# A change to a kernel

A Trainium2 kernel in raw Bass. Each change is traced through the code before it is run; then its result is given, and at the end why.

## The inputs

From the reference program:

~~~python
D_MODEL = 1024
BATCH = 1
SEQ = 512
DEPTH = 1
DEC_BATCH = 1
DEC_SEQ = 32
PAST_LEN = 128
CHUNK = 64
N_HEADS = D_MODEL // 128
HEAD_DIM = 64
V_DIM = 2 * HEAD_DIM
QK_WIDTH = N_HEADS * 2 * HEAD_DIM
V_WIDTH = N_HEADS * V_DIM
ROT_DIM = HEAD_DIM // 4
ROPE_THETA = 500000.0
ATTN_SCALE = HEAD_DIM ** -0.5
Q_BLOCK = 128
POOL_WINDOWS = (2, 4, 8, 16)
N_POOL_GROUPS = 4
POOL_WIDTH = D_MODEL // 2
POOL_GROUP_DIM = POOL_WIDTH // N_POOL_GROUPS
POOL_BUF = max(POOL_WINDOWS) - 1
N_EXPERT_GROUPS = 4
EXPERTS_PER_GROUP = 4
N_EXPERTS = N_EXPERT_GROUPS * EXPERTS_PER_GROUP
EXPERT_TOP_K = 2
EXPERT_HIDDEN = D_MODEL // 2
IN_WIDTH = POOL_WIDTH + 2 * QK_WIDTH + V_WIDTH + 2 * D_MODEL
IN_SPLITS = (POOL_WIDTH, POOL_WIDTH + QK_WIDTH, POOL_WIDTH + 2 * QK_WIDTH, POOL_WIDTH + 2 * QK_WIDTH + V_WIDTH)
RMS_EPS = 1e-6
kernel_name = 'hybrid_pool_diffattn_hiermoe_stream_step'
~~~

The reference program's inputs, by name, type and shape:

~~~text
x_prompt: float32 [1, 512, 1024]
x_sample: float32 [1, 32, 1024]
cache_k: float32 [1, 1, 128, 8, 128]
cache_v: float32 [1, 1, 128, 8, 128]
state_pool: float32 [1, 1, 15, 512]
norm_mix_g: float32 [1, 1024]
w_in: float32 [1, 1024, 5632]
b_gate: float32 [1, 2048]
lambda_q1: float32 [1, 64]
lambda_k1: float32 [1, 64]
lambda_q2: float32 [1, 64]
lambda_k2: float32 [1, 64]
subln_g: float32 [1, 128]
pool_w: float32 [1, 4, 128, 128]
pool_scale: float32 [1, 512]
w_pool_branch: float32 [1, 512, 1024]
w_attn_branch: float32 [1, 1024, 1024]
w_out: float32 [1, 1024, 1024]
norm_ffn_g: float32 [1, 1024]
w_router_group: float32 [1, 1024, 4]
b_router_group: float32 [1, 4]
w_router_expert: float32 [1, 4, 1024, 4]
b_router_expert: float32 [1, 4, 4]
w_expert_gate: float32 [1, 16, 1024, 512]
w_expert_up: float32 [1, 16, 1024, 512]
w_expert_down: float32 [1, 16, 512, 1024]
final_norm_g: float32 [1024]
~~~

## The kernel

This version passes the check below. Parts that the changes do not touch are left out, as marked.

~~~python
import math
from contextlib import ExitStack
import concourse.bass as bass
import numpy as np
from concourse import mybir
F32 = mybir.dt.float32
F32R = mybir.dt.float32r
I32 = mybir.dt.int32
ALU = mybir.AluOpType
ACT = mybir.ActivationFunctionType
AX = mybir.AxisListType
P = 128
D = 1024
KD = D // P
SEQ, DEC, PAST = 512, 32, 128
TOK = SEQ + DEC
HALF = TOK // 2
NT = 5
LAST = P - DEC
HEADS, HD, CHUNK = 8, 64, 64
ORDER = (0, 1, 2, 4, 3)
POOLW, NG, GD, BUF = 512, 4, 128, 15
# ... lines 23 to 40 left out
RA, S, RM = 4, 4, 24
C_ID, C_COS, C_SIN, C_INV, C_TRI, C_ONE = 0, 128, 288, 448, 508, 636
C_IOTA, C_VAL, C_LIST, C_STEP, C_TILE, C_NONE, C_SLOT, C_W = (
# ... lines 44 to 72 left out
def build(nc, a, o):
    base0 = nc.sbuf_base
    base0 = (base0 + 63) // 64 * 64
    K = 1024
    ends = [0]
    def at(name, off, shape, dt=F32):
        n = int(np.prod(shape[1:])) * 4
        ends[0] = max(ends[0], off + n)
        return nc.alloc_sbuf_tensor_at(name, shape, dt, offset=base0 + off)
# ... lines 82 to 89 left out
    with ExitStack() as ctx:
        sem = lambda n: ctx.enter_context(nc.semaphore(n))
# ... lines 92 to 95 left out
        cst = small("cst", [P, C_W])
# ... lines 97 to 105 left out
        rsx = small("rsx", [P, NT])
# ... lines 107 to 119 left out
        ydn = at("ydn", 98 * K + 128, [P, 2], I32)
        wgh = at("wgh", 98 * K, [P, NT, 2], F32R)
        wgl = at("wgl", 98 * K + 64, [P, NT, 2])
# ... lines 123 to 133 left out
        qh = hr("qh", [P, TOK], F32R)
        ql = hr("ql", [P, TOK], F32R)
        kh = hr("kh", [P, SEQ], F32R)
        kl = hr("kl", [P, SEQ], F32R)
# ... lines 138 to 144 left out
        dec = at("dec", 94 * K, [P, 2 * DEC * (KD + 1)], F32R)
# ... lines 146 to 148 left out
        sq = r0("sq", [P, 2, D])
        xn = r0("xn", [P, 2, D])
        r1 = region(HR)
        dd = r1("dd", [P, NG, TOK])
        ddh = r1("ddh", [P, NG, TOK], F32R)
        ddl = r1("ddl", [P, NG, TOK], F32R)
        B1 = r1("B1", [P, NG, UW])
        r2 = region(HR)
        mh = r2("mh", [P, KD, TOK], F32R)
        ml = r2("ml", [P, KD, TOK], F32R)
        rsq = at("rsq", r2.pos[0], [P, D])
        gt = r2("gt", [P, 2, TOK])
# ... lines 161 to 166 left out
        xg = r3("xg", [P, 2, D])
        xh = r3("xh", [P, KD, P], F32R)
        xl = r3("xl", [P, KD, P], F32R)
        slot_hot = at("slot_hot", r3.pos[0], [P, 2, NT, P], F32R)
# ... lines 171 to 174 left out
        item_w = at("item_w", r3.pos[0], [P, 2, 2, NT, TILE_COLS * EXPERTS], F32R)
        yb = r3("yb", [P, 2, D])
        oht = r3("oht", [P, 2, NT, EXPERTS])
        assert r3.pos[0] <= 99 * K, r3.pos[0]
        att = at("att", 99 * K, [P, NT, HEADS, P])
        r4 = region(100 * K + 512)
        plh = r4("plh", [P, NG, TOK], F32R)
        pll = r4("pll", [P, NG, TOK], F32R)
        hTh = at("hTh", 119 * K, [P, KD, TOK], F32R)
        hTl = at("hTl", 136 * K, [P, KD, TOK], F32R)
        mA = at("mA", 153 * K, [P, KD, TOK])
        U = at("U", 153 * K, [P, NG, UW])
        B2 = at("B2", 162 * K, [P, NG - 1, UW])
        gate = at("gate", 170 * K, [P, KD, TOK])
        rawA = at("rawA", 187 * K, [P, RA, SLOT])
        rawM = at("rawM", 99 * K, [P, RM, SLOT])
# ... lines 191 to 202 left out
        woh = [at(f"woh{i}", o * K, [P, 2, SLOT], F32R) for i, o in enumerate((99, 119))]
        wol = [at(f"wol{i}", o * K, [P, 2, SLOT], F32R) for i, o in enumerate((107, 127))]
        hb = at("hb", 187 * K, [P, 2, D])
        item_hot = at("item_hot", 195 * K, [P, 2, NT, TILE_COLS, EXPERTS], F32R)
        fy = at("fy", 99 * K, [P, NT, D])
        ob = at("ob", 139 * K, [P, NT, D])
# ... lines 209 to 214 stand in the diff
        ckv = at("ckv", 203 * K + 3584, [P, 2, P])
        stt = at("stt", 116 * K, [16, POOLW])
        pst = at("pst", 203 * K, [P, 2, POOLW])
        assert ends[0] + base0 <= nc.sbuf_usable_end, (ends[0], base0, nc.sbuf_usable_end)
# ... lines 219 to 225 stand in the diff
        dch, ach = sem("dve_chain"), sem("act_chain")
        ms_done, rt_done, xn_done, xt_mm, xt_hi, xt_lo = (sem(n) for n in (
            "ms_done", "root_done", "xn_done", "xt_mm", "xt_hi", "xt_lo"))
        st_in, st_mm, st_ev, pad_done = sem("state_in"), sem("state_mm"), sem("state_ev"), sem("pad_done")
        last_mm, ws_act, ws_dve, pool_done, dh_done, dl_done = (sem(n) for n in (
            "last_mm", "ws_act", "ws_dve", "pool_done", "pool_hi", "pool_lo"))
        out_done, lam_s, lam_e, lam_done = sem("out_done"), sem("lam_sums"), sem("lam_exp"), sem("lam_done")
        acc_mm, acc_ev, rope_done, vhi_done, vlo_done, ckv_in, kv_out = (sem(n) for n in (
            "acc_mm", "acc_ev", "rope_done", "vhi_done", "vlo_done", "ckv_in", "kv_out"))
        tr_mm, tr_hi, tr_lo, sc_mm, nb_done, exp_done, am_done, ta_mm, ath_done, atl_done, av_mm, av_ev = (
            sem(n) for n in ("tr_mm", "tr_hi", "tr_lo", "sc_mm", "nb_done", "exp_done", "am_done", "ta_mm",
                             "ath_done", "atl_done", "av_mm", "av_ev"))
        sq_done, cl_done, an_done, at_mm, at_hi, at_lo = sem("sq_done"), sem("clamp_done"), sem("an_done"), sem("at_mm"), sem("at_hi"), sem("at_lo")
        ab_sum, ab_hi, ab_lo, o_mm, o_ev = (sem(n) for n in (
            "ab_sum", "ab_hi", "ab_lo", "o_mm", "o_ev"))
        gb_in, h2_done, h2_mm, h2_ev, lg_mm, gd_done, ge_done, sel_done, pos_mm, hot_done, ls_mm, id_done, xg_clear = (
            sem(n) for n in ("gain_in", "h2_done", "h2_mm", "h2_ev", "lg_mm", "gd_done", "ge_done",
                             "sel_done", "pos_mm", "hot_done", "list_mm", "id_done", "xg_clear"))
        eps_done, warm_chain, dec_done = sem("eps_done"), sem("warm_chain"), sem("dec_done")
        cum_done, gb_mm, gb_ev, gate_done = sem("cum_done"), sem("gate_mm"), sem("gate_ev"), sem("gate_done")
        sp_go, pl_mm, pa_half, part_mm = sem("sp_go"), sem("pool_map"), sem("pool_branch_half"), sem("gate_part")
        m_raw = [sem(f"m_raw{i}") for i in range(RM)]
        m_hi, m_lo, m_mm, p_go, xg_mm, xg_hi, xg_lo = (sem(n) for n in (
            "m_hi", "m_lo", "m_mm", "pool_go", "xg_mm", "xg_hi", "xg_lo"))
        si_done, hid_done, hid_mm, hid_hi, hid_lo, y_ev = (sem(n) for n in (
            "silu_done", "hid_done", "hid_mm", "hid_hi", "hid_lo", "y_ev"))
        g_in = [sem(f"gather_in{i}") for i in range(2)]
        y_out = [sem(f"y_out{i}") for i in range(2)]
        Y0 = (3 * 16, 2 * 16)
        EXTRA = (ROWS - EXPERTS) // 2
# ... lines 256 to 262 stand in the diff
        y15_sum, rs15, y15_done = sem("last_sum"), sem("last_scale"), sem("last_done")
        g_ch, s_ch = sem("gather_copy"), sem("scatter_copy")
        id_m = cst[:, C_ID:C_ID + P]
        col = lambda t: slice(P * t, P * t + P) if t < 4 else slice(TOK - P, TOK)
# ... lines 267 to 269 left out
        ws, jobs = [], []
        def job(stage, i, views):
            jobs.append((stage, i, list(range(len(ws), len(ws) + len(views)))))
            ws.extend(views)
        for i in range(2):
            job("u", i, [columns(w_in, 256 * i, 4 * q) for q in range(2)])
        for i in range(4):
            job("gA", i, [columns(w_in, GATE0 + 256 * i, 4 * q) for q in range(2)])
            if i == 2:
                job("pl", 1, [a["pool_w"][0].rearrange("g c e -> c g e")])
                jobs.insert(len(jobs) - 2, ("pl", 0, [len(ws) - 1]))
# ... lines 281 to 284 left out
        H0 = len(ws)
# ... lines 286 to 289 left out
        LAST_ROWS, MAP = (next(j for j, (s, i, _) in enumerate(jobs) if (s, i) == v) for v in (("last", 0), ("pl", 1)))
        act_jobs = [j for j, (s, _, _) in enumerate(jobs) if s != "pA"]
        dve_jobs = [j for j, (s, _, _) in enumerate(jobs) if s in ("pl", "pA")]
# ... lines 293 to 298 left out
            return slice(PLACE[t], PLACE[t] + (P * (t + 1) if t < 4 else 2 * P))
        FINAL = (4, 0, 1, 2, 3)
        AT_BANKS = (4, 6, 4, 6, 4)
        TOKEN_PARTS = (slice(0, 2 * P), slice(2 * P, TOK))
        LAST_TILE = ORDER[-1]
        HALVES = (slice(0, HD), slice(HD, P))
        X_BANKS, FIRST_SPLITS = (4, 0, 6, 2, 4), (-1, 0, 1, 2, 3)
        U_CUT = 2 * P
        U_HALVES = (slice(0, U_CUT), slice(U_CUT, TOK))
        IDLE = (3, 2, 24, 8, 5, 0, 9)
        FIRST = EXPERTS - TAIL
        def words(n):
            if n < H0:
                return 512 if n == jobs[MAP][2][0] else SLOT
            return WH if n < GB0 else SLOT
        def later_source(n):
            if n < AB0:
                m, q = divmod(n - GB0, 2)
                return columns(w_in, GATE0 + D + 256 * m, 4 * q)
# ... lines 318 to 322 left out
        def head_source(h, k):
            return w_in[P * k:P * (k + 1), Q0:Q0 + 3 * D].rearrange(
# ... lines 325 to 339 left out
                return wh[:, sl, :], wl[:, sl, :]
            return woh[m][:, q - 2, :], wol[m][:, q - 2, :]
        block = ctx.enter_context(nc.Block())
# ... lines 343 to 358 stand in the diff
            sp.dma_start(bg[:], a["b_gate"][0].rearrange("(c p) -> p c", p=P), allow_slow_non_contiguous=True).then_inc(w_small, 16)
            sp.dma_start(psc[:], a["pool_scale"][0].rearrange("(c p) -> p c", p=P), allow_slow_non_contiguous=True).then_inc(w_small, 16)
            sp.dma_start(sbg[:], a["subln_g"][0].rearrange("(p c) -> p c", c=1)).then_inc(w_small, 16)
            for i, n in enumerate(("lambda_q1", "lambda_k1", "lambda_q2", "lambda_k2")):
                sp.dma_start(lamv[:, i, :], a[n][0].partition_broadcast(P)).then_inc(w_small, 16)
            sp.dma_start(wr[:, :, 0:EG], a["w_router_group"][0].rearrange("(k p) g -> p k g", p=P)).then_inc(w_small, 16)
            for g in range(EG):
                sp.dma_start(wr[:, :, EG + EPG * g:EG + EPG * (g + 1)],
                             a["w_router_expert"][0, g].rearrange("(k p) e -> p k e", p=P)).then_inc(w_small, 16)
            sp.dma_start(gk[:], a["norm_ffn_g"][0].rearrange("(k p) -> p k", p=P), allow_slow_non_contiguous=True).then_inc(w_small, 16)
            sp.dma_start(rb[:, 0:EG], a["b_router_group"][0].partition_broadcast(P)).then_inc(w_small, 16)
            sp.dma_start(rb[:, EG:20], a["b_router_expert"][0].rearrange("g e -> (g e)").partition_broadcast(P)).then_inc(w_small, 16)
            for n in range(4, H0):
                load(n, ws[n])
                if n == H0 - 1:
                    sp.wait_ge(ws_act, count(act_jobs, LAST_ROWS))
                    for k, dst in enumerate((o["new_pool_prompt"], o["new_pool_sample"])):
                        sp.dma_start(dst[0, 0], pst[P - BUF:P, k, :]).then_inc(out_done, 16)
            def load_head(n, h, q):
                sp.wait_ge(lo_done, n - RA + 1)
                sp.sem_inc(sp_go, 1)
# ... lines 380 to 388 left out
            def head_loads(h):
                g = h - 1
                for q in range(4):
                    n = H0 + 4 * h + 4 + q
                    if isinstance(h, int) and h == HEADS - 1:
                        load(n, later_source(n))
                    else:
                        load_head(n, h + 1, q)
                    if q == 0:
# ... lines 398 to 400 left out
                        sp.sem_inc(sp_go, 1)
                        for k in range(2):
                            sp.dma_start(ckv[:, k, :], a[("cache_k", "cache_v")[k]][0, 0, :, g + 1, :]).then_inc(ckv_in, 16)
            def head_out(g):
                sp.wait_ge(rope_done, g + 1)
                sp.sem_inc(sp_go, 1)
                for j, (dp, ds) in enumerate(((new_k, new_ks), (new_v, new_vs))):
                    c = slice(P * (j + 1), P * (j + 2))
                    sp.dma_start(dp[:, g, :].rearrange("(t p) c -> p t c", p=P), qkv[:, 0:4, c]).then_inc(kv_out, 16)
                    sp.dma_start(ds[:, g, :], qkv[LAST:P, 4, c]).then_inc(kv_out, 16)
# ... lines 411 to 417 left out
            for n in range(GB0 + 4, O0):
                src = later_source(n)
                load(n, src)
            sp.wait_ge(an_done, 1)
            sp.dma_start(gb[:], a["norm_ffn_g"][0].partition_broadcast(P)).then_inc(gb_in, 16)
# ... lines 423 to 434 left out
            for n in range(O0, NCH):
                load(n, later_source(n))
# ... lines 437 to 443 left out
            def start_sums(i):
                t = ORDER[i]
                sp.wait_ge(o_ev, NT + i + 1)
                dst, r = (acc_rows[t * P:(t + 1) * P], slice(0, P)) if t < 4 else (acc_rows[SEQ:TOK], slice(LAST, P))
# ... lines 448 to 461 left out
            sp.dma_start(gb[:], a["final_norm_g"].partition_broadcast(P)).then_inc(gb_in, 16)
            def next_load(slot, e, c, n):
                sp.wait_ge(m_lo, n - RM + 1)
                sp.sem_inc(sp_go, 1)
# ... lines 466 to 475 left out
                    for par in range(2):
                        for c in range(12):
                            next_load(12 * par + c, first + par, c, 12 * EXPERTS + 24 * eh + 12 * par + c)
# ... lines 479 to 487 stand in the diff
                sp.dma_start(dst, ob[r, t, :]).then_inc(f_out, 16)
            sp.wait_ge(f_out, 16 * 2)
            sp.wait_ge(f_late, 16 * 3)
# ... lines 491 to 493 left out
        def _(pool):
            def gather(i, par, c=None):
# ... lines 496 to 498 left out
                pool.sem_inc(p_go, 1)
                fetch(par, idn[:, par:par + 1])
            def fetch(par, rows):
                pool.indirect_dma_start(xg[:, par, :], None, h2d[:, :], bass.IndirectOffsetOnAxis(ap=rows, axis=0),
                                        bounds_check=TOK - 1, oob_is_err=False).then_inc(g_in[par], 16)
            def scatter(i, ip, par, c=None):
# ... lines 505 to 507 left out
                pool.sem_inc(p_go, 1)
                pool.wait_ge(y_ev, 2 * i + 3)
                pool.sem_inc(p_go, 1)
                pool.wait_ge(y_out[1 - par], 16 * ip + Y0[1 - par] + 16 * par)
                pool.sem_inc(p_go, 1)
                pool.indirect_dma_start(acc_rows[:, :], bass.IndirectOffsetOnAxis(ap=ydn[:, par:par + 1], axis=0),
                                        yb[:, par, :], None, bounds_check=TOK - 1, oob_is_err=False,
                                        compute_op=ALU.add).then_inc(y_out[par], 16)
            for i, t in enumerate(ORDER):
# ... lines 517 to 522 left out
                else:
                    pool.dma_start(h2d[SEQ:TOK], hb[LAST:P, i % 2, :]).then_inc(y_out[i % 2], 16)
# ... lines 525 to 534 left out
            def pair(ip, ahead=None):
                for par in range(2):
# ... lines 537 to 539 left out
                    pool.sem_inc(p_go, 1)
# ... lines 541 to 550 left out
            pool.sem_inc(p_go, 1)
            scatter(2 * ip, ip, 0, ROWS - 2)
            pool.wait_ge(y_out[0], 16 * ip + Y0[0] + 16)
            pool.sem_inc(p_go, 1)
            pool.indirect_dma_start(xg[:, 0, :], None, acc_rows[:, :],
                                    bass.IndirectOffsetOnAxis(ap=idi[:, ROWS - 1:ROWS], axis=0),
                                    bounds_check=TOK - 1, oob_is_err=False).then_inc(g_in[0], 16)
            def late_rows(j):
                t = FINAL[j]
                pool.wait_ge(f_done, j + 1)
                pool.indirect_dma_start(o["y_prompt"][0], bass.IndirectOffsetOnAxis(ap=kept[:, ORDER.index(t):ORDER.index(t) + 1], axis=0),
                                        ob[:, t, :], None, bounds_check=SEQ - 1, oob_is_err=False).then_inc(f_late, 16)
# ... lines 563 to 566 left out
            pool.indirect_dma_start(o["y_prompt"][0], bass.IndirectOffsetOnAxis(ap=idi[:, ROWS - 1:ROWS], axis=0),
                                    yb[:, 0, :], None, bounds_check=SEQ - 1, oob_is_err=False).then_inc(y_out[1], 16)
# ... lines 569 to 573 left out
        def _(act):
# ... lines 575 to 592 left out
            def split_to(n):
                while split[0] <= n:
                    hi(split[0])
                    split[0] += 1
            def root(rows, t, scratch, done, src=x):
                roots[0] += 1
                nc.scalar.activation(scratch, src[rows, t, :], ACT.Square, accum_out=rsx[rows, t:t + 1]).then_inc(ach, 1)
                act.wait_ge(ach, roots[0])
                nc.scalar.activation(rsx[rows, t:t + 1], rsx[rows, t:t + 1], ACT.Sqrt, scale=1.0 / D,
                                     bias=eps[rows]).then_inc(done, 1)
            roots, every, warms = [0], slice(0, P), [0]
            def warm(function):
                warms[0] += 1
# ... lines 606 to 617 stand in the diff
                b, n0, c0 = X_BANKS[t], P if t < 4 else DEC, P * t
                v = ps[:, b:b + 2, :].rearrange("p b (k n) -> p b k n", k=4)[:, :, :, P - n0:P]
                if t == 4:
                    nc.scalar.activation(dec_hi.rearrange("p (b k) n -> p b k n", b=2), v, ACT.Copy)
                nc.scalar.activation(hTh[:, :, c0:c0 + n0].rearrange("p (b k) n -> p b k n", b=2), v,
                                     ACT.Copy).then_inc(xt_hi, 1)
            mean_square(0)
            mean_square(1)
            for t in range(NT):
                if t + 2 < NT:
                    mean_square(t + 2)
                rows_hi(t)
                split_to(FIRST_SPLITS[t])
            act.wait_ge(st_mm, 1)
            act.wait_ge(pad_done, 1)
            nc.scalar.activation(U[:, :, BUF + SEQ:US], ps[:, 6, :].rearrange("p (g n) -> p g n", g=4)[:, :, 0:BUF],
                                 ACT.Copy).then_inc(st_ev, 1)
            act.wait_ge(lam_s, 1)
            nc.scalar.activation(lame[:], lame[:], ACT.Exp).then_inc(lam_e, 1)
            act.wait_ge(w_small, 15 * 16)
            for j, (stage, i, chunks) in enumerate(jobs):
                if chunks:
                    split_to(min(chunks[-1] + (0 if (stage, i) == ("pl", 0) else 3), H0 + 2))
# ... lines 641 to 650 left out
                if stage == "u":
                    early, late = (ps[:, b + 2 * h:b + 2 * h + 2, :] for h in range(2))
                    n1 = SEQ - U_CUT
                    nc.scalar.activation(U[:, 2 * i:2 * i + 2, BUF:BUF + U_CUT], early[:, :, 0:U_CUT], ACT.Copy)
                    nc.scalar.activation(U[:, 2 * i:2 * i + 2, BUF + U_CUT:BUF + SEQ], late[:, :, 0:n1], ACT.Copy)
# ... lines 656 to 695 left out
            def output(g, i):
                for c, t in enumerate(GROUPS[i]):
# ... lines 698 to 707 left out
            def exponentials(g, i):
# ... lines 709 to 712 left out
                for m in range(2):
                    act.wait_ge(nb_done, 2 * NGR * g + 2 * i + m + 1)
                    for c, t in enumerate(GROUPS[i]):
# ... lines 716 to 719 left out
            def attend(g, nxt, early=None, last=False):
# ... lines 721 to 728 left out
                nc.scalar.activation(qh[:, 0:SEQ], ps[:, 5, :], ACT.Copy)
                nc.scalar.activation(kh[:], ps[:, 6, :], ACT.Copy).then_inc(tr_hi, 1)
                act.wait_ge(tr_mm, 2 * g + 2)
                nc.scalar.activation(qh[:, SEQ:TOK], ps[:, 7, LAST:P], ACT.Copy)
# ... lines 733 to 768 left out
            act.sem_inc(sq_done, NT)
# ... lines 770 to 818 left out
            for t in range(NT):
# ... lines 820 to 825 left out
                nc.scalar.activation(hTh[:, :, c0:c0 + n0].rearrange("p (b k) n -> p b k n", b=2), v,
                                     ACT.Copy, scale=sbg[:, 0:1]).then_inc(at_hi, 1)
            split_to(AB0 + 3)
# ... lines 829 to 832 left out
            for m in range(4):
                split_to(AB0 + 2 * m + (4 if m < 3 else 5))
# ... lines 835 to 837 left out
            nc.scalar.activation(decm_hi, mA[:, :, SEQ:TOK], ACT.Copy).then_inc(ab_hi, 1)
            split_to(NCH - 1)
# ... lines 840 to 847 left out
            for s in range(2 * NT):
# ... lines 849 to 852 left out
                nc.scalar.activation(rsq[:, 512 * (s % 2):512 * (s % 2) + 512], x[:, t, hs], ACT.Square, scale=D ** -0.5,
# ... lines 854 to 861 left out
                if m:
                    act.wait_ge(ach, roots[0])
                    act.wait_ge(eps_added, 1)
                    nc.scalar.activation(rsx[:, i:i + 1], ssx[:, t, 1:2], ACT.Sqrt, bias=ssx[:, t, 0:1]).then_inc(rt_done, 1)
# ... lines 866 to 876 left out
            def rows_hi(i, par):
                act.wait_ge(xg_mm, i + 2)
                nc.scalar.activation(xh[:].rearrange("p (b k) n -> p b k n", b=2),
                                     ps[:, 2:4, :].rearrange("p b (k n) -> p b k n", k=4), ACT.Copy).then_inc(xg_hi, 1)
            def item(ip, par, row=None, final=False):
# ... lines 882 to 908 left out
                rows_hi(i + 1, 1 - par)
# ... lines 910 to 917 left out
            act.sem_inc(y_ev, 1)
# ... lines 919 to 924 left out
            def finish(ip):
                item(ip, 0, ROWS - 2)
                item(ip, 1, final=True)
                squared = {}
# ... lines 929 to 935 stand in the diff
                def final_root(j):
                    t = FINAL[j]
                    r = every if t < 4 else slice(LAST, P)
                    act.wait_ge(ach, squared[j])
                    nc.scalar.activation(rsx[r, t:t + 1], rsx[r, t:t + 1], ACT.Sqrt, scale=1.0 / D, bias=eps[r]).then_inc(f_rt, 1)
# ... lines 941 to 958 left out
                nc.scalar.activation(root15[:], sum15[:, 1:2], ACT.Sqrt, scale=1.0 / D, bias=sum15[:, 0:1]).then_inc(f_rt, 1)
# ... lines 960 to 972 left out
        def _(dve):
            V = nc.vector
            links = [0]
            def link(ins, base=0):
                links[0] += 1
                ins.then_inc(dch, 1)
                dve.wait_ge(dch, base + links[0])
# ... lines 980 to 989 left out
            def split_to(n):
                while split[0] <= n:
                    lo(split[0])
                    split[0] += 1
            V.memset(eps[:], EPS).then_inc(eps_done, 1)
            V.memset(hTh[:, 0, 0:512].bitcast(F32), 1.0).then_inc(eps_done, 1)
            V.memset(U[:, :, 0:BUF], 0.0).then_inc(pad_done, 1)
            V.memset(shift[:, 0:1], math.log(MAP_SCALE))
# ... lines 998 to 1018 stand in the diff
                    normalise(t + 2)
                dve.wait_ge(xt_hi, t + 1)
                v, oh, ol = rows_lo(t, X_BANKS[t])
                if t == 4:
                    V.tensor_tensor(dec_lo.rearrange("p (b k) n -> p b k n", b=2), v, oh, ALU.subtract)
                V.tensor_tensor(ol, v, oh, ALU.subtract).then_inc(xt_lo, 1)
                split_to(FIRST_SPLITS[t])
            dve.wait_ge(w_small, 15 * 16)
            for i in range(2):
                ins = V.scalar_tensor_tensor(out=lamv[:, 2 * i, :], in0=lamv[:, 2 * i, :], scalar=1.0,
                                             in1=lamv[:, 2 * i + 1, :], op0=ALU.mult, op1=ALU.mult,
                                             accum_out=lame[:, i:i + 1])
            ins.then_inc(lam_s, 1)
            V.tensor_scalar(sbg[:], sbg[:], 1.0 - LAM_INIT, None, ALU.mult)
# ... lines 1033 to 1036 left out
            def pool_steps():
# ... lines 1038 to 1046 left out
                for g, w in enumerate(WINDOWS):
                    sums = B1[:, g, :] if g % 2 == 0 else B2[:, g - 1, :]
                    inv = cst[:, C_INV + BUF * g:C_INV + BUF * (g + 1)]
                    V.tensor_tensor(dd[:, g, 0:BUF], sums[:, BUF:2 * BUF], inv, ALU.mult)
                    V.scalar_tensor_tensor(out=dd[:, g, BUF:SEQ], in0=sums[:, 2 * BUF:BUF + SEQ], scalar=1.0 / w,
                                           in1=U[:, g, 2 * BUF:BUF + SEQ], op0=ALU.mult, op1=ALU.subtract)
                    link(V.scalar_tensor_tensor(out=dd[:, g, SEQ:TOK], in0=sums[:, US:UW], scalar=1.0 / w,
                                                in1=U[:, g, US:UW], op0=ALU.mult, op1=ALU.subtract))
                    ins = V.tensor_tensor(dd[:, g, 0:BUF], dd[:, g, 0:BUF], U[:, g, BUF:2 * BUF], ALU.subtract)
                    if g == NG - 1:
# ... lines 1057 to 1059 left out
            split_to(6)
            for j, (stage, i, chunks) in enumerate(jobs):
# ... lines 1062 to 1066 left out
                if chunks:
                    split_to(min(chunks[-1] + (0 if (stage, i) == ("pl", 0) else 3), H0 + 2))
# ... lines 1069 to 1103 left out
            def probs(g, i, lk):
# ... lines 1105 to 1109 left out
                for c, t in enumerate(GROUPS[i]):
# ... lines 1111 to 1114 left out
            def largest(g, i, lk):
                dve.wait_ge(sc_mm, NGR * g + i + 1)
                n = len(GROUPS[i])
                for c, t in enumerate(GROUPS[i]):
                    r = keys_at(t)
                    ins = V.memset(ps[0:HD, 5:7, r.stop - CHUNK:r.stop] if t < 4 else ps[:, 5:7, r.start:r.start + LAST], NEG)
                    (mark if c < n - 1 else lk)(ins)
                for m in range(2):
                    for c, t in enumerate(GROUPS[i]):
# ... lines 1124 to 1266 left out
            V.tensor_copy(decm_lo, ml[:, :, SEQ:TOK].bitcast(F32)).then_inc(ab_lo, 1)
            split_to(NCH - 4)
            def add_half(s):
# ... lines 1270 to 1274 left out
                else:
                    link(V.tensor_tensor(x[LAST:P, t, hs], ps[2 * DEC:LAST, s % 4, :], x[LAST:P, t, hs], ALU.add))
                    V.tensor_tensor(x[LAST:P, t, hs], ps[LAST:P, s % 4, :], x[LAST:P, t, hs], ALU.add).then_inc(o_ev, 1)
# ... lines 1278 to 1303 left out
            dve.wait_ge(gb_in, 32)
# ... lines 1305 to 1449 left out
            dve.sem_inc(hid_done, 1)
# ... lines 1451 to 1463 left out
            def finish(ip):
# ... lines 1465 to 1472 left out
                def final_turn(j):
                    t = FINAL[j]
                    turn_root(ROOTS[j], rsx[0 if t < 4 else LAST:P, t:t + 1])
                def final_rows(j):
                    t = FINAL[j]
                    r = slice(0 if t < 4 else LAST, P)
                    dve.wait_ge(dch, turned[ROOTS[j]])
                    V.scalar_tensor_tensor(out=ob[r, t, :], in0=fy[r, t, :], scalar=rsx[r, t:t + 1], in1=gb[r],
                                           op0=ALU.mult, op1=ALU.mult).then_inc(f_done, 1)
                dve.wait_ge(gb_in, 48)
# ... lines 1483 to 1494 left out
                V.tensor_scalar(sum15[:, 0:1], sum15[:, 0:1], 1.0 / D, EPS, ALU.mult, ALU.add).then_inc(rs15, 1)
# ... lines 1496 to 1500 left out
                V.scalar_tensor_tensor(out=yb[:, 0, :], in0=yb[:, 1, :], scalar=root15[:], in1=gb[:], op0=ALU.mult,
# ... lines 1502 to 1515 left out
        def _(pe):
            T = nc.tensor
            def three(out, sh, sl, mh_, ml_, start, stop, **kw):
                T.matmul(out, sh, mh_, start=start, stop=False, **kw)
                T.matmul(out, sh, ml_, start=False, stop=False, **kw)
                return T.matmul(out, sl, mh_, start=False, stop=stop, **kw)
            def turn_rows(t):
                pe.wait_ge(xn_done, t + 1)
                if t >= 4:
                    pe.wait_ge(xt_lo, t - 3)
                for k in range(KD):
                    ins = T.transpose(ps[:, X_BANKS[t] + k // 4, P * (k % 4):P * (k % 4 + 1)],
                                      xn[:, t % 2, P * k:P * k + P], id_m)
                ins.then_inc(xt_mm, 1)
            def idle_turns(n, bank):
                for _ in range(n):
                    T.transpose(ps[:, bank, 0:P], id_m, id_m)
# ... lines 1533 to 1544 stand in the diff
                    pe.wait_ge(lo_done, n + 1)
                    sl = n % S
                    for kk in range(4):
                        for c in range(2):
# ... lines 1549 to 1556 left out
            def pool_columns(i, banks, k, h):
                n, tc = jobs[i][2][k // 4], U_HALVES[h]
                pe.wait_ge(lo_done, n + 1)
                for c in range(2):
                    wc = slice(256 * (k % 4) + P * c, 256 * (k % 4) + P * (c + 1))
                    ins = three(ps[:, banks + 2 * h + c, 0:tc.stop - tc.start], wh[:, n % S, wc], wl[:, n % S, wc],
                                hTh[:, k, tc], hTl[:, k, tc], k == 0, k == KD - 1)
# ... lines 1564 to 1583 stand in the diff
                    first_columns()
                    continue
                if j == 1:
                    pe.wait_ge(st_ev, 1)
# ... lines 1588 to 1590 left out
                        pe.wait_ge(ws_dve, count(dve_jobs, j - 2))
                if stage == "pA" and i == 0:
                    pe.wait_ge(ws_act, count(act_jobs, MAP))
# ... lines 1594 to 1601 stand in the diff
                    stationary(chunks, b, plh, pll, 0, NG - 1)
                elif stage == "last":
                    for k, c1 in enumerate((BUF + SEQ, UW)):
                        for g in range(NG):
                            ins = T.transpose(ps[:, b + k, P * g:P * g + P], U[:, g, c1 - P:c1], id_m)
# ... lines 1607 to 1618 left out
            def project_first():
                def tile(j, t):
                    sl, wc = H0 % S, slice(384 * j, 384 * j + 384)
                    if t < 4:
                        return three(ps[:, t, 0:384], hTh[:, j, col(t)], hTl[:, j, col(t)], wh[:, sl, wc], wl[:, sl, wc],
                                     j == 0, False)
                    both = dec[:, 2 * DEC * j:2 * DEC * j + P]
                    T.matmul(ps[:, t, 0:384], both, wh[:, sl, wc], start=j == 0, stop=False)
                    return T.matmul(ps[:, t, 0:384], both, wl[:, sl, wc], start=False, stop=False)
# ... lines 1628 to 1640 left out
            def project(h, j, after={}):
# ... lines 1642 to 1646 left out
                for t in range(NT):
# ... lines 1648 to 1651 left out
                    if t < 4:
                        ins = three(ps[:, t, 0:384], hTh[:, j, col(t)], hTl[:, j, col(t)], wh[:, sl, wc], wl[:, sl, wc],
                                    j == 0, j == KD - 1)
                    else:
                        both = dec[:, 2 * DEC * j:2 * DEC * j + P]
                        T.matmul(ps[:, t, 0:384], both, wh[:, sl, wc], start=j == 0, stop=False)
                        ins = T.matmul(ps[:, t, 0:384], both, wl[:, sl, wc], start=False, stop=j == KD - 1)
# ... lines 1659 to 1664 left out
            def turn(g):
# ... lines 1666 to 1668 left out
                for m in range(2):
                    for t in range(4):
                        ins = T.transpose(ps[:, 5 + m, P * t:P * t + P], qkv[:, t, P * m:P * m + P], id_m)
# ... lines 1672 to 1674 left out
                for m in range(2):
                    T.transpose(ps[:, 7, P * m:P * m + P], qkv[:, 4, P * m:P * m + P], id_m)
                pe.wait_ge(ckv_in, 32 * (g + 1))
                T.transpose(ps[:, 7, 2 * P:3 * P], ckv[:, 0, :], id_m).then_inc(tr_mm, 1)
            def scores(g, i):
# ... lines 1680 to 1684 left out
                for t in GROUPS[i]:
                    for low_q, low_k in ((False, False), (True, False), (False, True)):
                        for m, r in enumerate(HALVES):
                            keys = (kl if low_k else kh)[r, 0:P * (t + 1)] if t < 4 else (ktl if low_k else kth)[r, :]
                            ins = T.matmul(ps[:, 5 + m, keys_at(t)], (ql if low_q else qh)[r, col(t)], keys,
                                           start=not (low_q or low_k), stop=low_k)
                ins.then_inc(sc_mm, 1)
            def turn_probs(g, i):
# ... lines 1693 to 1695 left out
                for k in range(4):
                    ins = T.transpose(ps[:, 7, P * k:P * k + P], E[i % 2][:, 0, P * k:P * k + P], id_m)
                ins.then_inc(ta_mm, 1)
            def values(g, i):
                pe.wait_ge(atl_done, NGR * g + i + 1)
                for c, t in enumerate(GROUPS[i]):
                    vs = range(t + 1) if t < 4 else (4, NT)
                    k0, o0 = PLACE[t] // P, 2 * P * c
                    for kb, v in enumerate(vs):
                        T.matmul(ps[:, 7, o0:o0 + 2 * P], ath[:, k0 + kb, :], vv[:, v], start=kb == 0, stop=False)
                        ins = T.matmul(ps[:, 7, o0:o0 + P], atl[:, k0 + kb, :], vv[:, v, 0, :], start=False, stop=kb == len(vs) - 1)
# ... lines 1707 to 1960 left out
            pe.sem_inc(m_mm, 1)
# ... lines 1962 to 2010 left out
~~~

## The check

Each version is built for the chip and then run in the instruction-level simulator with its race detector on. The run must end, and the outputs must be finite and agree with the reference within bounds. A version can fail by a data race, a semaphore race, a deadlock, NaN or inf, wrong values, a read of memory that it has not written, or a refusal by the build. The simulator fills memory that was never written with NaN and refuses most reads of bytes that still belong to an earlier tile.

## Change 1, to the kernel above

~~~diff
--- before.py
+++ after.py
@@ -209,6 +209,7 @@
         fsq = at("fsq", 159 * K, [P, 2, D])
         sq15 = at("sq15", 167 * K, [P, D])
         gb = at("gb", 203 * K, [P, D])
+        gain = at("gain", 170 * K, [1, D])
         rot = at("rot", 203 * K, [P, 4, 160])
         fin = at("fin", 203 * K + 160, [P, NT, HEADS])
         clamped = at("clamped", 96 * K + 256, [P, NT, P])
@@ -219,7 +220,7 @@
         ps = ctx.enter_context(nc.psum_tensor("ps", [P, 8, 512], F32))
         h2d = nc.dram_tensor("h2_rows", [TOK, D], F32, kind="Internal").ap()
         acc_rows = nc.dram_tensor("sum_rows", [TOK, D], F32, kind="Internal").ap()
-        id_in, cst_in, w_small, x_in = sem("id_in"), sem("cst_in"), sem("w_small"), [sem(f"x_in{t}") for t in range(NT)]
+        id_in, cst_in, w_small, rows_in = sem("id_in"), sem("cst_in"), sem("w_small"), [sem(f"rows_in{t}") for t in range(NT)]
         raw_in = [sem(f"raw_in{i}") for i in range(RA)]
         raw_h = [sem(f"raw_head{i}") for i in range(RA)]
         hi_done, lo_done, mm_done = sem("hi_done"), sem("lo_done"), sem("mm_done")
@@ -256,7 +257,8 @@
         LAST_SQUARES = 3 * NT + 4
         ROOTS = (1, 2, 3, 5, 6)
         eps_added = sem("eps_added")
-        fy_in = [sem(f"fy_in{i}") for i in range(NT)]
+        gain_mm, gain_ev = sem("gain_spread"), sem("gain_copied")
+        SUMS_IN = [32] * 4 + [48]
         f_out, f_rt, f_done = (sem(n) for n in ("f_out", "f_root", "f_done"))
         ids_done, f_late = sem("ids_done"), sem("f_late")
         acc_in, wgt_done, lw_mm, lw_done = sem("acc_in"), sem("wgt_done"), sem("lw_mm"), sem("lw_done")
@@ -343,16 +345,18 @@
         @block.sync
         def _(sp):
             xp, xs = a["x_prompt"][0], a["x_sample"][0]
-            sp.dma_start(x[:, 0, :], xp[0:P]).then_inc(x_in[0], 16)
+            sp.dma_start(x[:, 0, :], xp[0:P]).then_inc(rows_in[0], 16)
             def load(n, src):
                 if n >= RA:
                     sp.wait_ge(lo_done, n - RA + 1)
                 sp.dma_start(raw_view(n, src), src).then_inc(raw_in[n % RA], 16)
-            for t in range(1, 4):
-                sp.dma_start(x[:, t, :], xp[t * P:(t + 1) * P]).then_inc(x_in[t], 16)
-            sp.dma_start(x[0:LAST, 4, :], xp[SEQ - LAST:SEQ]).then_inc(x_in[4], 16)
-            sp.dma_start(x[LAST:P, 4, :], xs).then_inc(x_in[4], 16)
-            for n in range(4):
+            for n, t in enumerate(range(1, 4)):
+                sp.dma_start(x[:, t, :], xp[t * P:(t + 1) * P]).then_inc(rows_in[t], 16)
+                if n < 2:
+                    load(n, ws[n])
+            sp.dma_start(x[0:LAST, 4, :], xp[SEQ - LAST:SEQ]).then_inc(rows_in[4], 16)
+            sp.dma_start(x[LAST:P, 4, :], xs).then_inc(rows_in[4], 16)
+            for n in range(2, 4):
                 load(n, ws[n])
             sp.dma_start(cst[:, P:C_W], a["cst"][:, P:C_W]).then_inc(cst_in, 16)
             sp.dma_start(stt[0:BUF, :], a["state_pool"][0, 0]).then_inc(st_in, 16)
@@ -479,9 +483,9 @@
             pairs = sp.snap(more * EXTRA + EXPERTS // 2)
             sp.wait_ge(m_lo, 24 * pairs - 12)
             sp.wait_ge(y_out[0], 16 * pairs + Y0[0])
-            sp.dma_start(fy[LAST:P, 4], acc_rows[SEQ:TOK]).then_inc(fy_in[4], 16)
+            sp.dma_start(fy[LAST:P, 4], acc_rows[SEQ:TOK]).then_inc(rows_in[4], 16)
             for t in range(4):
-                sp.dma_start(fy[:, t], acc_rows[P * t:P * (t + 1)]).then_inc(fy_in[t], 16)
+                sp.dma_start(fy[:, t], acc_rows[P * t:P * (t + 1)]).then_inc(rows_in[t], 16)
             for j, t in enumerate(FINAL[:2]):
                 dst, r = (o["y_prompt"][0, t * P:(t + 1) * P], slice(0, P)) if t < 4 else (o["y_sample"][0], slice(LAST, P))
                 sp.wait_ge(f_done, j + 1)
@@ -606,12 +610,12 @@
                 if warms[0] > 1:
                     act.wait_ge(warm_chain, warms[0] - 1)
                 nc.scalar.activation(warmed[:], eps[:], function).then_inc(warm_chain, 1)
+            act.dma_start(gain[:], a["norm_mix_g"]).then_inc(gb_in, 16)
             act.dma_start(cst[:, C_ID:C_ID + P], a["cst"][:, C_ID:C_ID + P]).then_inc(id_in, 16)
-            act.dma_start(gb[:], a["norm_mix_g"][0].partition_broadcast(P)).then_inc(gb_in, 16)
             act.wait_ge(eps_done, 1)
             warm(ACT.Sqrt)
             def mean_square(t):
-                act.wait_ge(x_in[t], 16 if t < 4 else 32)
+                act.wait_ge(rows_in[t], 16 if t < 4 else 32)
                 root(every, t, sq[:, t % 2, :], rt_done)
             def rows_hi(t):
                 act.wait_ge(xt_mm, t + 1)
@@ -929,7 +933,7 @@
                 def final_square(j):
                     t = FINAL[j]
                     r = every if t < 4 else slice(LAST, P)
-                    act.wait_ge(fy_in[t], 16)
+                    act.wait_ge(rows_in[t], SUMS_IN[t])
                     roots[0] += 1
                     nc.scalar.activation(fsq[r, j % 2, :], fy[r, t, :], ACT.Square, accum_out=rsx[r, t:t + 1]).then_inc(ach, 1)
                     squared[j] = roots[0]
@@ -998,21 +1002,24 @@
             V.memset(shift[:, 1:2], 0.0)
             V.memset(dec[:, 0:2 * DEC].bitcast(F32), 0.0)
             V.memset(idi[:, ROWS:ROWS + 2], 0)
-            dve.wait_ge(gb_in, 16)
             def rows_lo(t, b):
                 n0, c0 = P if t < 4 else DEC, P * t
                 v = ps[:, b:b + 2, :].rearrange("p b (k n) -> p b k n", k=4)[:, :, :, P - n0:P]
                 oh = hTh[:, :, c0:c0 + n0].bitcast(F32).rearrange("p (b k) n -> p b k n", b=2)
                 ol = hTl[:, :, c0:c0 + n0].rearrange("p (b k) n -> p b k n", b=2)
                 return v, oh, ol
-            def normalise(t):
+            def normalise(t, gain_row=gb[:]):
                 dve.wait_ge(rt_done, t + 1)
                 link(V.reciprocal(rsx[:, t:t + 1], rsx[:, t:t + 1]))
                 if t >= 2:
                     dve.wait_ge(xt_mm, t - 1)
-                V.scalar_tensor_tensor(out=xn[:, t % 2, :], in0=x[:, t, :], scalar=rsx[:, t:t + 1], in1=gb[:],
+                V.scalar_tensor_tensor(out=xn[:, t % 2, :], in0=x[:, t, :], scalar=rsx[:, t:t + 1], in1=gain_row,
                                        op0=ALU.mult, op1=ALU.mult).then_inc(xn_done, 1)
-            normalise(0)
+            spread = ps[:, 6:8, :].rearrange("p b n -> p (b n)")
+            dve.wait_ge(gain_mm, 1)
+            normalise(0, spread)
+            link(V.tensor_copy(gb[:], spread))
+            dve.sem_inc(gain_ev, 1)
             normalise(1)
             for t in range(NT):
                 if t + 2 < NT:
@@ -1533,12 +1540,16 @@
             pe.wait_ge(eps_done, 2)
             for _ in range(19):
                 T.matmul(ps[:, X_BANKS[0], :], hTh[:, 0, 0:P], hTh[:, 0, 0:512], start=True, stop=True)
+            pe.wait_ge(gb_in, 16)
+            for b in range(2):
+                ins = T.matmul(ps[:, 6 + b, :], hTh[0:1, 0, 0:P].bitcast(F32), gain[0:1, 512 * b:512 * b + 512],
+                               start=True, stop=True)
+            ins.then_inc(gain_mm, 1)
             pe.wait_ge(id_in, 16)
-            for t in range(NT - 1):
-                idle_turns((0, 2, 3, 8)[t], X_BANKS[t])
+            for t in range(2):
+                idle_turns((0, 2)[t], X_BANKS[t])
                 turn_rows(t)
-            pe.wait_ge(xt_lo, 1)
-            idle_turns(9, X_BANKS[0])
+            idle_turns(9, X_BANKS[1])
             def stationary(chunk_ids, banks, rhs_h, rhs_l, k_first, k_last):
                 k = k_first
                 for n in chunk_ids:
@@ -1564,20 +1575,27 @@
                 if h and k % 4 == 3:
                     ins.then_inc(mm_done, 1)
             def first_columns():
-                for h in range(2):
-                    pe.wait_ge(xt_lo, 2 if h == 0 else NT)
-                    for k in range(KD):
-                        pool_columns(0, 0, k, h)
-                        if h == 0 and k == 1:
-                            turn_rows(NT - 1)
-                    if h == 0:
-                        pe.wait_ge(xt_lo, NT)
-                        pe.wait_ge(cst_in, 16)
-                        pe.wait_ge(st_in, 16)
-                        for g in range(NG):
-                            ins = T.transpose(ps[:, 6, P * g:P * g + BUF], stt[0:BUF, P * g:P * g + P],
-                                              cst[0:BUF, C_ID:C_ID + BUF])
-                        ins.then_inc(st_mm, 1)
+                pe.wait_ge(xt_lo, 2)
+                for q, t in ((0, 2), (1, 3)):
+                    for k in range(4 * q, 4 * q + 4):
+                        pool_columns(0, 0, k, 0)
+                    if t == 2:
+                        pe.wait_ge(gain_ev, 1)
+                    turn_rows(t)
+                for q in range(2):
+                    for k in range(4 * q, 4 * q + 4):
+                        pool_columns(1, 4, k, 0)
+                    if q == 0:
+                        turn_rows(NT - 1)
+                pe.wait_ge(xt_lo, NT)
+                for k in range(KD):
+                    pool_columns(0, 0, k, 1)
+                pe.wait_ge(cst_in, 16)
+                pe.wait_ge(st_in, 16)
+                for g in range(NG):
+                    ins = T.transpose(ps[:, 6, P * g:P * g + BUF], stt[0:BUF, P * g:P * g + P],
+                                      cst[0:BUF, C_ID:C_ID + BUF])
+                ins.then_inc(st_mm, 1)
             for j, (stage, i, chunks) in enumerate(jobs):
                 b = 4 * (j % 2)
                 if j == 0:
@@ -1594,8 +1612,7 @@
                     pe.wait_ge(ws_dve, count(dve_jobs, MAP))
                 if stage == "u":
                     for k in range(KD):
-                        for h in range(2):
-                            pool_columns(i, b, k, h)
+                        pool_columns(i, b, k, 1)
                 elif stage == "gA":
                     stationary(chunks, b, hTh, hTl, 0, KD - 1)
                 elif stage == "pA":
~~~

### Trace

1. The diff in order.
 - `gain`, [1, D] F32 at 170K, is added.
 - `x_in` becomes `rows_in`, and `fy_in` goes. `gain_mm`, `gain_ev` and `SUMS_IN` are added.
 - SP: chunks 0 and 1 are loaded between the x tiles, all on `rows_in` or `raw_in`. The fy loads now raise `rows_in`.
 - ACT: it loads `gain` instead of a broadcast `gb`. `mean_square` and `final_square` wait on `rows_in`.
 - DVE: `gb_in` 16 is no longer waited for. `normalise(0, spread)` reads PSUM banks 6 and 7, then `gb` is copied from them and `gain_ev` rises.
 - PE: two matmuls spread the gain into banks 6 and 7. The opening loop shrinks to tiles 0 and 1, and the nine idle transposes move to `X_BANKS[1]`.
 - PE: `first_columns` is reordered, with tiles 2, 3 and 4 turned inside it and job 1's first half done early. The later "u" stage does half 1 only.

2. Do the reused semaphores keep their counts? `rows_in[0..3]` reach 16 from x, then 32 from fy. `rows_in[4]` reaches 32 from two x DMAs, then 48. `SUMS_IN = [32] * 4 + [48]` agrees. The fy DMAs are issued after `sp.wait_ge(m_lo, 24 * pairs - 12)`, long after ACT met 16 or 32 in `mean_square`. The work behind `m_lo` depends on those norms. The early waits therefore cannot be met by fy increments. Closed.

3. Does `gb_in` still count? The `gain` DMA gives 16. The SP load of `norm_ffn_g`, after `an_done`, gives 32, and the final gain gives 48. DVE waits for 32 and 48 as before, and PE waits for 16 before its spread matmuls. The counts agree.

4. Are the bytes of `gain` free at the start? It covers 170K to 174K on partition 0. `gate` starts there, but belongs to the later gate stage. `sq15` (167K to 171K) is used at the end. `B2` begins at 162K. With U's four rows needing at most 9K between 153K and 162K, a row is at most 2304 bytes, so B2's three rows end by 168.75K. Lines 191 to 202 are left out, so no more can be said there.

5. Is the spread legal and fed? The stationary operand is `hTh[0:1, 0, 0:P].bitcast(F32)`, written as 1.0 by the DVE memset, and PE waits `eps_done` 2. The moving operand is `gain[0:1, 512*b:...]`, F32, 512 columns, one bank for each b. With K = 1 each partition gets the gain row. DVE waits `gain_mm` 1, raised by the second matmul; the Trainium skill's TensorE page states that matmuls complete in program order, so both banks are written. `normalise(0, spread)` has x in SBUF and one tensor input in PSUM, which is allowed.

6. Is `gb` ready for `normalise(1)`? `link(V.tensor_copy(gb[:], spread))` raises `dch` and waits for it, so the copy is complete before `dve.sem_inc(gain_ev, 1)` and before the next read. PE waits `gain_ev` 1 before `turn_rows(2)` writes banks 6 and 7. Nothing else prints to banks 6 and 7 in between. That hand-off is ordered.

7. The opening PE turns, run by hand with `X_BANKS = (4, 0, 6, 2, 4)`.
 - t = 0: `idle_turns(0, 4)`, then `turn_rows(0)` waits `xn_done` 1, fills banks 4 and 5, and sets `xt_mm` to 1.
 - t = 1: `idle_turns(2, 0)` writes bank 0, columns 0:128. `turn_rows(1)` waits `xn_done` 2, fills banks 0 and 1, and the last transpose sets `xt_mm` to 2.
 - Then `idle_turns(9, X_BANKS[1])` runs `T.transpose(ps[:, bank, 0:P], id_m, id_m)` nine times with bank = 0.

8. Does anything hold those nine transposes until tile 1 has been read? The removed line was `pe.wait_ge(xt_lo, 1)`, and its idle bank was `X_BANKS[0]` = 4, already drained by DVE at that count. The new code has no wait between `turn_rows(1)` and the nine writes. The next wait, `pe.wait_ge(xt_lo, 2)`, is in `first_columns`, after them. The helper body has no wait either.

9. The readers: ACT in `rows_hi(1)` waits `xt_mm` 2 and copies `ps[:, 0:2, ...]` into `hTh`. DVE then waits `xt_hi` 2 and subtracts, reading the same banks, before it sets `xt_lo` to 2. Neither read is ordered with the nine writes to bank 0, columns 0:128, all partitions. The bytes overlap exactly with transposed chunk k = 0 of tile 1. The Trainium skill's PSUM page says a TensorE write against a ScalarE or VectorE read of one bank and quadrant collides without arbitration. Even without collision, identity values replace real rows. This suspicion does not close.

10. `first_columns` next. `pool_columns(0, 0, k, 0)` writes banks 0 and 1 after `xt_lo` 2, so those banks are drained. `turn_rows(3)` uses banks 2 and 3, not yet used by half 1. Then `pool_columns(1, 4, k, 0)` for k = 0..3 accumulates in banks 4 + 2*0 + c, that is 4 and 5.

11. Between q = 0 and q = 1 comes `turn_rows(NT - 1)`, with `X_BANKS[4]` = 4, which fills all 512 columns of banks 4 and 5. The partial sums of k = 0..3 are overwritten. PE then runs k = 4..7 into banks 4 and 5 with no wait for `xt_lo` 5, while ACT's `rows_hi(4)`, released by `xt_mm` 5, reads them. That is a second unordered pair, and wrong sums besides.

12. Half 1 of job 0 writes banks 2 and 3 after `xt_lo` NT, and the state transposes use bank 6 after tile 2 has been drained. `mm_done` is raised only for half 1 at k = 3 and k = 7, in the same order of chunks. These places close.

13. Weighing: steps 8 and 9 give an unordered write against reads of bank 0, present on every schedule because no semaphore joins them. Step 11 repeats the kind on banks 4 and 5. Wrong values would follow, but the race on tile 1 comes first in program order. The forecast is a data race in PSUM bank 0 between the idle transposes and the ACT and DVE reads of tile 1.

Verdict before the run: it fails with a data race (chance of passing: 3 in 100).

### Result

The version failed with a data race.

~~~text
PsumBankConflict: PSUM bank conflict (core 0): Activation READ(ps) and the earlier PE WRITE(ps) both use PSUM bank 0, partitions 0-31, and nothing orders them: the earlier instruction is PE instruction #48 and engine Activation is only synchronized with PE instructions through #39.
Prior Instruction I-4132 :  PE Matmult out=[dt.float32@ps_set:[[4096, 128], [1, 128]]] in=[dt.float32@cst_52_set:[[934, 128], [1, 128]], dt.float32@cst_52_set:[[934, 128], [1, 128]]] start_tensor_calc=True stop_tensor_calc=True is_transpose=True tile_size=(128, 128) tile_position=(0, 0) 
Current Instruction I-1206 : ACT Activation wait:S[xt_mm]>=2 out=[dt.float32r@hTh_124_set+128:[[4352, 128], [544, 8], [1, 128]]] in=[dt.float32@ps_set:[[4096, 128], [1, 1024]], 0, 1, 0] func=ActivationFunctionType.Copy  update:S[xt_hi]++1
~~~

## Trying a fix

Steps 8 and 9 found it: Activation, released by `xt_mm` 2, is synchronized through PE #39, the end of `turn_rows(1)`; PE #48 is the ninth idle transpose into bank 0. Bank 2 is unread then. Step 11's tile 4 moves to drained banks 6 and 7.

~~~diff
--- before.py
+++ after.py
@@ -305,5 +305,5 @@
         LAST_TILE = ORDER[-1]
         HALVES = (slice(0, HD), slice(HD, P))
-        X_BANKS, FIRST_SPLITS = (4, 0, 6, 2, 4), (-1, 0, 1, 2, 3)
+        X_BANKS, FIRST_SPLITS = (4, 0, 6, 2, 6), (-1, 0, 1, 2, 3)
         U_CUT = 2 * P
         U_HALVES = (slice(0, U_CUT), slice(U_CUT, TOK))
@@ -1530,5 +1530,5 @@
                 pe.wait_ge(xn_done, t + 1)
                 if t >= 4:
-                    pe.wait_ge(xt_lo, t - 3)
+                    pe.wait_ge(xt_lo, t - 1)
                 for k in range(KD):
                     ins = T.transpose(ps[:, X_BANKS[t] + k // 4, P * (k % 4):P * (k % 4 + 1)],
@@ -1550,5 +1550,5 @@
                 idle_turns((0, 2)[t], X_BANKS[t])
                 turn_rows(t)
-            idle_turns(9, X_BANKS[1])
+            idle_turns(9, X_BANKS[3])
             def stationary(chunk_ids, banks, rhs_h, rhs_l, k_first, k_last):
                 k = k_first
~~~

Bank 2 has no reader until `turn_rows(3)` refills it. Tile 4 now waits for `xt_lo` 3, which says tile 2 is drained, and leaves job 1's sums in banks 4 and 5 whole. DVE reaches that count without tile 4, so no deadlock arises; the state transposes still wait for `xt_lo` NT. The risk is a left-out use of `X_BANKS` or of the bytes of `gain` at 170K. A pass is likely. Chance of passing: 85 in 100.

The patched version passed the check.

The run confirms that the patched version passes; it was not run on a chip. It cures the race without adding a wait. The `X_BANKS` and `t - 1` hunks, not tested alone, mend step 11's overwrite; tile 4 now waits for tile 2's drain instead of tile 0's. The forecast's "without tile 4" is false: DVE runs `normalise(4)` before it raises `xt_lo` to 3; tile 4's transposes are not needed.

## Why change 1 failed

The Trainium skill's PSUM page decides the case: a TensorE write and a ScalarE or VectorE access to one bank and quadrant must be ordered.

Before the change, `pe.wait_ge(xt_lo, 1)` stood in front of the nine turns, and they went to `X_BANKS[0]`, a bank already drained at that count. After it, they follow `turn_rows(1)` with no wait and go to `X_BANKS[1]`, the bank that tile 1's readers have just been released to read.

On a chip the accesses can collide, and even without a collision the identity can replace tile 1's first chunk.

The trace in hindsight. The forecast was right; steps 7 to 9 decided it.

Step 11 is false where it takes the missing wait for `xt_lo` 5 as "a second unordered pair". `pool_columns(1, 4, k, 0)` for k = 4..7 uses chunk 3 and waits for `lo_done` 4. DVE calls `split_to(3)` only after tile 4's subtraction, which itself follows ACT's `xt_hi` 5. The body of `lo` is left out, so that it raises `lo_done` once per chunk is likely, not shown. Step 13 repeats the error in "repeats the kind on banks 4 and 5".

The overwrite of the partial sums in banks 4 and 5 that step 11 names is real by the code, though no run showed it.

Step 4 rested on left-out lines.

To carry over. When filler PE work is moved or loses its wait, check that each access of another engine to its PSUM bank and quadrants, above all a reader that a ready semaphore has released, is ordered before or after it. When matmul groups are interleaved with transposes, check that no transpose lands in a bank holding an open partial sum.
